# A change to a kernel

A Trainium2 kernel in raw Bass. Each change is traced through the code before it is run; then its result is given, and at the end why.

## The inputs

From the reference program:

~~~python
D_MODEL = 1024
BATCH = 1
SEQ = 256
DEPTH = 1
SSD_D_INNER = 1024
SSD_HEAD_DIM = 64
SSD_HEADS = SSD_D_INNER // SSD_HEAD_DIM
SSD_GROUPS = 2
SSD_STATE = 128
SSD_CONV = 4
SSD_CHUNK = 128
SSD_CONV_DIM = SSD_D_INNER + 2 * SSD_GROUPS * SSD_STATE
ATTN_HEAD_DIM = 128
ATTN_HEADS_PER_GROUP = 4
DILATED_GROUPS = ((128, 1), (512, 4), (2048, 16))
ATTN_HEADS = ATTN_HEADS_PER_GROUP * len(DILATED_GROUPS)
ATTN_WIDTH = ATTN_HEADS * ATTN_HEAD_DIM
ATTN_OUT_WIDTH = ATTN_HEADS_PER_GROUP * ATTN_HEAD_DIM
POOL_WINDOWS = (2, 4, 8, 16)
POOL_WIDTH = 1024
POOL_GROUP_WIDTH = POOL_WIDTH // len(POOL_WINDOWS)
N_BRANCHES = 3
D_FF = 4 * D_MODEL
EPS = 1e-6
IN_SIZES = (SSD_D_INNER, SSD_CONV_DIM, SSD_HEADS, ATTN_WIDTH, ATTN_WIDTH, ATTN_WIDTH, POOL_WIDTH, N_BRANCHES * D_MODEL)
IN_WIDTH = SSD_D_INNER + SSD_CONV_DIM + SSD_HEADS + 3 * ATTN_WIDTH + POOL_WIDTH + N_BRANCHES * D_MODEL
DEPTH_2 = 2
HEAD_DIM = 64
A_Q_HEADS = 8
A_KV_HEADS = 2
WINDOW = 128
N_BUCKETS = 32
def setup_inputs(seed=0):
    out = dict(first_inputs(seed))
    for name, value in second_inputs(seed + 1).items():
        if name != "x":
            out[name + "_2"] = value
    return out
def setup_inputs(seed=0):
    import zlib
    import numpy as np
    out = dict(_drawn_inputs(seed))
    spreads = {}
    factors = {'conv_b': 8.0,
     'd_skip': 6.009,
     'ssd_norm_w': 3.493,
     'q_norm_w': 7.292,
     'k_norm_w': 6.938,
     'pool_scale': 3.257,
     'rel_bias_2': 3.86,
     'norm_mix_w_2': 5.2,
     'norm_ffn_w_2': 6.277,
     'final_norm_w_2': 25.036,
     'attn_sinks_2': 48.611,
     'dn_norm_w_2': 8.0,
     'lru_conv_b_2': 39.894,
     'lru_gate_a_b_2': 200.0,
     'lru_gate_x_b_2': 64.0,
     'moe_router_b_2': 28.536}
    for name, (base, spread) in spreads.items():
        noise = np.random.default_rng([zlib.crc32(name.encode()), seed]).standard_normal(out[name].shape)
        drawn = base * np.exp(spread * noise) if base else spread * noise
        out[name] = jnp.asarray(drawn.astype(out[name].dtype))
    for name, factor in factors.items():
        out[name] = (out[name] * factor).astype(out[name].dtype)
    return out
~~~

## The kernel

This version passes the check below. Parts that the changes do not touch are left out, as marked.

~~~python
import math
from contextlib import ExitStack
import numpy as np
import concourse.bass as bass
from concourse import mybir
P = 128
F32 = mybir.dt.float32
F32R = mybir.dt.float32r
ACT = mybir.ActivationFunctionType
ALU = mybir.AluOpType
AX = mybir.AxisListType
D = 1024
S = 256
KT = D // P
TT = S // P
NEG = -1.0e30
# ... lines 17 to 23 left out
EXPERTS = 8
ROUNDS = TT * EXPERTS
# ... lines 26 to 35 left out
def constant_columns():
# ... lines 37 to 39 left out
    parts = {
# ... lines 41 to 47 left out
        "causal_neg": np.where(k <= m, 0.0, NEG),
        "causal64_neg": np.where((k <= m) & block, 0.0, NEG),
        "eps": np.full((P, 1), EPS),
# ... lines 51 to 56 stand in the diff
        if w == 1:
            parts["level1"] = -1.0 * (same & (m % 2 == 1) & (k % 2 == 0))
        else:
            parts[f"level{w}"] = same & (k % (2 * w) >= w) & (m % (2 * w) < w)
    for g, w in enumerate(POOL_WINDOWS):
        lag = m - k
        parts[f"pool_first{g}"] = ((lag >= 0) & (lag < w)) / np.minimum(m + 1.0, w) - (lag == 0)
# ... lines 64 to 106 left out
LATER_STAGES = ("ff1", "ff2", "ffn", "ffn_down", "cd_xy", "cd_y", "cd_sc", "cd_out")
# ... lines 108 to 110 left out
class Plan:
# ... lines 112 to 117 left out
    def add(self, name, chunks):
        self.stage[name] = (len(self.chunks), self.steps)
        for pieces, kt, n, steps in chunks:
            self.steps += steps
            per = PART // n
            first = len(self.parts)
            if name in SPLIT_STAGES:
                self.parts += [(len(self.chunks), k, min(k + per, kt)) for k in range(0, kt, per)]
            self.parts_of.append(range(first, len(self.parts)))
            self.chunks.append((pieces, kt, n, self.steps))
# ... lines 128 to 142 left out
    def down(name, a, rows, steps=1):
# ... lines 144 to 177 left out
    both = []
# ... lines 179 to 202 left out
    def __call__(self, ins, sem=None):
        sem = sem or self.step
# ... lines 205 to 207 left out
    def settle(self):
        self.eng.wait_ge(*self.last)
# ... lines 210 to 217 left out
XN, EG, EH, ES, ESEL, ELAST, EROW, EY, MO, FROW = 10240, 12288, 13312, 14336, 15360, 15616, 15872, 16128, 17152, 18176
EROWS = (9216, 11264)
GATE1, GATE2, GATE_LAST, LAST_AT, LAST_TMP = 400, 402, 404, 406, 408
# ... lines 221 to 230 left out
LOUT, LRAW, LX, LY, LB, LR, LI, LA = 0, 3072, 5248, 7296, 9344, 12416, 14464, 16512
# ... lines 232 to 242 left out
UNITS = 6
HALVES = 2 * RING + 1
SLAB = 3072
SLAB_PART = SLAB // 2
SUMS_AT = {2: 5, 4: 1}
def build(nc, w, consts_dram, const_at, out, scratch):
    with ExitStack() as ctx:
        def sb(name, *shape):
            return ctx.enter_context(nc.sbuf_tensor(name, [P, *shape], F32))
        sems = {}
        def sem(name):
            if name not in sems:
                sems[name] = ctx.enter_context(nc.semaphore(name))
            return sems[name]
# ... lines 257 to 260 left out
        gain = sb("gain", D)
        shift = sb("shift", 2, 2 * KT)
# ... lines 263 to 265 left out
        router = sb("router", KT, EXPERTS)
        small = sb("small", 640)
        rounds = ctx.enter_context(nc.sbuf_tensor("rounds", [P, 3 + 2 * TT], mybir.dt.int32))
        slot_of = sb("slot_of", TT, ROUNDS + 1)
        h_low = ctx.enter_context(nc.sbuf_tensor("h_low", [P, KT, S], F32R))
        with ExitStack() as early:
            part_high = early.enter_context(nc.sbuf_tensor("part_high", [P, HIGHS, PART], F32R))
            slab, ada, arena_t, ring, hT = (
                early.enter_context(nc.sbuf_tensor(name, [P, *shape], F32))
# ... lines 275 to 277 left out
        with ExitStack() as rounded:
            _, arena_split, ring_low, h_high = (
                rounded.enter_context(nc.sbuf_tensor(name, [P, *shape], F32R))
# ... lines 281 to 286 left out
        def split_sb(name, *shape):
            return ctx.enter_context(nc.sbuf_tensor(name, [P, *shape], F32R))
        HALF = SLOT // 2
        w_high, w_low = split_sb("w_high", 3, HALF), split_sb("w_low", 2, HALF)
        tokens_hl = split_sb("tokens_hl", 2, KT, P)
# ... lines 292 to 294 left out
        ps = ctx.enter_context(nc.psum_tensor("ps", [P, 8, 512], F32))
        A = alloc_views(arena_t)
        slab_a = A(SLAB_AT, 3, 2 * D)
        slab_b = slab[:].rearrange("p a n -> p (a n)").rearrange("p (a n) -> p a n", n=D)
        TABLES = {"pool": ("pool_first0", "dist00", POOL_AT), "dist": ("dist00", "bucket_line", DIST_AT)}
        def con(name):
            o, n = const_at[name]
            return consts[:, o:o + n]
        def table(name):
            first, _, at = TABLES[name[:4]]
# ... lines 305 to 317 left out
        ident, ones = con("ident"), con("ones")
        plan = make_plan(w)
        slopes = alibi_slopes(HEADS)
        SPREAD = {"dt_bias": (0, 16), "a_log": (16, 16), "d_skip": (32, 16), "attn_sinks_2": (48, 8),
                  "dn_a_log_2": (56, 8), "dn_dt_bias_2": (64, 8), "moe_router_b_2": (72, 8)}
        def spr(name):
            o, n = SPREAD[name]
            return spread[:, o:o + n]
        ssd_ident16, ssd_causal16 = (arena_t[:, SMASK + 64 * i:SMASK + 64 * i + 64].bitcast(mybir.dt.bfloat16)
                                     for i in range(2))
# ... lines 328 to 338 stand in the diff
        def cd_tile(x_, k):
            return cd_tiles(x_, k, k + 1)
# ... lines 341 to 346 left out
        lin_done = sem("lin_done")
# ... lines 348 to 352 left out
        def lin0(name):
            return plan.stage[name][1]
# ... lines 355 to 375 left out
        def _(sp):
# ... lines 377 to 389 left out
            for i, (pieces, kt, n, _) in enumerate(plan.chunks):
# ... lines 391 to 403 left out
                for name, stage in (("dist", "v"), ("pool", "pool_mix")):
                    if i == plan.stage[stage][0]:
                        first, end, at = TABLES[name]
# ... lines 407 to 412 left out
                if i == plan.stage["qkv_b"][0]:
                    skew = bass.AP(tensor=scratch.tensor, offset=127, ap=[[8 * 384 - 1, P], [384, 8], [1, 256]])
                    sp.wait_ge(lin_done, lin0("ff2") + 8)
                    sp.dma_start(A(T5_OFF, 8, 256), skew).then_inc(sem("bias_in"), 16)
                for off, src in pieces:
                    m = src.shape[1] * src.shape[2]
                    dst = ring[:, i % RING, off:off + m].rearrange("p (k n) -> p k n", n=src.shape[2])
                    sp.dma_start(dst, src).then_inc(w_landed[i % RING], 16)
# ... lines 421 to 430 left out
            def expert_weights(before, e, from_half=0):
                for m in range(from_half, E_STEPS):
                    sp.wait_ge(sem("low_ready"), e * E_STEPS + (before * E_STEPS + m - HALVES + 1))
                    expert_half(e, m)
            for m in range(2 * RING):
                if m % 2 == 0:
                    sp.wait_ge(lin_done, plan.chunks[len(plan.chunks) - RING + m // 2][3])
                expert_half(0, m)
            sp.wait_ge(sem("routed"), 1)
            expert_half(0, 2 * RING)
# ... lines 441 to 447 stand in the diff
                    expert_weights(EXPERTS, e)
            sp.end_ifs()
            for t in range(TT):
                for h in range(2):
                    sl = slice(h * 512, (h + 1) * 512)
                    sp.wait_ge(sem("x_final"), 2 * TT + 2 * t + h + 1)
                    sp.dma_start(out[0, t * P:(t + 1) * P, sl], A(EROWS[t], D)[:, sl]).then_inc(out_written, 16)
            sp.wait_ge(out_written, 16 * 2 * TT)
# ... lines 456 to 465 left out
        def _(pool):
            first = ada_w[0].rearrange("(p k) n -> p k n", p=P)
# ... lines 468 to 483 left out
            for u in range(1, UNITS):
                pool.wait_ge(sem("mod_summed"), 2 * u + 1)
# ... lines 486 to 491 left out
                for j in range(2 * KT):
# ... lines 493 to 495 left out
                    rows = ada_w[u // 2].rearrange("(p k) n -> p k n", p=P)[:, j // 2, c:c + SLAB_PART]
                    pool.dma_start(slab[:, j % 2, :], rows).then_inc(sem(f"slab_full{j % 2}"), 16)
                if u == 3:
# ... lines 499 to 503 left out
                    pool.wait_ge(sem("operand_ready"), OPERAND_READY["beta_decay"])
# ... lines 505 to 507 left out
                    for t in range(TT):
                        pool.wait_ge(sem("kv_copied"), 2 + t + 1)
                        nc.gpsimd.tensor_tensor(by_head(kdec[:, t, :]), by_head(kbg[:, t, :]), per_token(SEG + 16, t), ALU.mult
                                                ).then_inc(sem("kv_scaled"), 1)
# ... lines 512 to 524 stand in the diff
            G = nc.gpsimd
            def two(c):
                return small[:, c:c + 2]
            top = two(568), two(570)
            gate = two(GATE1), two(GATE2)
# ... lines 530 to 537 left out
            for j in range(2):
                L(G.tensor_copy(rounds[:, 2 + TT * j:2 + TT * j + TT], top[j]))
                L(G.tensor_scalar(in_last[j], back[j], 0.5, None, ALU.is_ge))
# ... lines 541 to 544 left out
            L(G.tensor_tensor(two(LAST_AT), back[0], back[1], ALU.add))
            L.settle()
# ... lines 547 to 553 stand in the diff
            for j in range(2):
                L(G.tensor_tensor(gate[j], gate[j], in_last[j], ALU.subtract))
            L(G.tensor_tensor(two(GATE_LAST), in_last[0], in_last[1], ALU.add))
            pool.wait_ge(sem("pool_moved"), 16)
            pool.dma_start(A(EROW, TT * P), last_slots.rearrange("(a n) -> a n", a=1).broadcast_to([P, TT * P])
# ... lines 559 to 586 left out
        def _(pe):
# ... lines 588 to 592 left out
            def h_ready(u, t, k):
                pe.wait_ge(sem("h_odd" if k % 2 else "h_even"), (u - 1) * KT + 4 * t + k // 2 + 1)
# ... lines 595 to 699 left out
                                pe.wait_ge(sem("mod_taken"), unit + 2)
# ... lines 701 to 713 left out
                            mm.then_inc(sem("down_out"), 1)
# ... lines 715 to 726 left out
                mm.then_inc(sem("mod_summed"), 1)
# ... lines 728 to 732 left out
                mm.then_inc(sem("mod_summed"), 1)
# ... lines 734 to 738 left out
                mm.then_inc(sem("mod_summed"), 1)
# ... lines 740 to 743 left out
                mm.then_inc(sem("mod_summed"), 1)
            def turn_token(u, t):
                src = A(XN_OF[u], TT, D)
                pe.wait_ge(sem("x_scaled"), TT * u + t + 1)
                for k in range(KT):
                    mm = pe.transpose(ps[:, 4 * t + k % 2, (k // 2) * P:(k // 2 + 1) * P], src[:, t, k * P:(k + 1) * P],
                                      ident)
                mm.then_inc(sem("h_turned"), 1)
            def stay_awake(bank, n):
                for _ in range(n):
                    pe.matmul(ps[:, bank, :], ident, consts[:, 0:512], start=True, stop=True)
            def turn_first(t):
                pe.wait_ge(sem("x_scaled"), t + 1)
                for k in range(KT):
                    mm = pe.transpose(first_turned(t, k), A(XN_OF[0], TT, D)[:, t, k * P:(k + 1) * P], ident)
                mm.then_inc(sem("h_turned"), 1)
# ... lines 760 to 763 left out
                    pe.wait_ge(sem("mod_taken"), u + 2)
# ... lines 765 to 772 left out
            pe.wait_ge(sem("operand_ready"), OPERAND_READY["line_lhs"])
# ... lines 774 to 914 left out
            pe.wait_ge(sem("operand_ready"), OPERAND_READY["dtA"])
            pe.matmul(ps[:, 5, 0:32], con("until"), small[:, 32:64], start=True, stop=True)
            pe.matmul(ps[:, 5, 32:48], con("after"), dtA[:, 0, :], start=True, stop=True).then_inc(sem("product_done"), 1)
# ... lines 918 to 942 left out
                pe.wait_ge(sem("operand_ready"), OPERAND_READY[f"y_normed{t}"])
# ... lines 944 to 946 left out
                mm.then_inc(sem("product_done"), 1)
# ... lines 948 to 956 left out
            mm.then_inc(sem("product_done"), 1)
# ... lines 958 to 965 left out
            mm.then_inc(sem("product_done"), 1)
            token_part("z", 0, 3, z0)
            pe.wait_ge(sem("operand_ready"), OPERAND_READY["xs_taken"])
            token_part("z", 1, 0, z1)
            pe.wait_ge(sem("operand_ready"), OPERAND_READY["ssd_inputs"])
# ... lines 971 to 974 left out
            mm.then_inc(sem("product_done"), 1)
# ... lines 976 to 982 left out
            mm.then_inc(sem("product_done"), 1)
# ... lines 984 to 993 left out
                        pe.wait_ge(sem("operand_ready"), OPERAND_READY["yoff_out"])
# ... lines 995 to 1006 left out
                pe.wait_ge(sem("operand_ready"), OPERAND_READY[f"mix_done{t}"])
# ... lines 1008 to 1010 left out
                mm.then_inc(sem("product_done"), 1)
# ... lines 1012 to 1025 left out
                    pe.wait_ge(sem("gain_out"), 1)
# ... lines 1027 to 1045 left out
            pe.wait_ge(sem("gain_out"), 2)
# ... lines 1047 to 1114 left out
            pe.wait_ge(sem("operand_ready"), OPERAND_READY["dn_g"])
# ... lines 1116 to 1138 left out
                mm.then_inc(sem("product_done"), 1)
# ... lines 1140 to 1179 left out
            pe.wait_ge(sem("operand_ready"), OPERAND_READY["kb"])
# ... lines 1181 to 1309 left out
                        mm.then_inc(sem("down_out"), 1)
# ... lines 1311 to 1317 left out
                        pe.wait_ge(sem("gain_out"), 3)
# ... lines 1319 to 1323 left out
            def lru_product(at, g0):
                wt = A(at, KT, P)
                pe.wait_ge(sem("tables_in"), 64)
                for g in range(g0, g0 + 4):
                    if g >= 4:
                        pe.wait_ge(sem("lru_gate"), 2 * (g - 3))
                    else:
                        pe.wait_ge(sem("vector2"), 1 + g // 2)
# ... lines 1332 to 1335 left out
                    mm.then_inc(sem("product_done"), 1)
            for c in range(7):
# ... lines 1338 to 1343 left out
                if c == 1:
                    pe.wait_ge(sem("gain_out"), 4)
                name, first = (("cd_xy", 0), ("cd_y", 3), ("cd_sc", 4))[(c >= 3) + (c >= 4)]
                feature_chunk(name, c - first, 2 * (c % 2) if c else 6, first_of=None if c else 4)
# ... lines 1348 to 1366 stand in the diff
            pe.matmul(ps[:, 1, 8:16], con("until"), mask[:, 1, :], start=False, stop=True).then_inc(sem("routed"), 1)
            pe.matmul(ps[:, 7, 0:8], ones, mask[:, 0, :], start=True, stop=False)
            pe.matmul(ps[:, 7, 0:8], ones, mask[:, 1, :], start=False, stop=True).then_inc(sem("routed"), 1)
            xn, hidden = A(XN, TT, D), A(EH, 2, 512)
# ... lines 1371 to 1383 left out
            def number_tokens():
                for t in range(TT):
                    mm = pe.matmul(ps[:, 4, 0:1], select[:, t, :], con("token_number")[:, t:t + 1], start=(t == 0),
                                   stop=(t == TT - 1))
                mm.then_inc(sem("routed"), 1)
            def turn_fetched():
                for k in range(KT):
                    mm = pe.transpose(ps[:, k // 4, (k % 4) * P:(k % 4 + 1) * P], xn[:, 0, k * P:(k + 1) * P], ident)
# ... lines 1392 to 1398 stand in the diff
                def last_product(m, acts, k0):
                    high, low = (a.rearrange("p (k n) -> p k n", n=D) for a in half_of(m)[1:])
                    pe.wait_ge(sem("high_ready"), i * E_STEPS + (m + 1))
                    for h in range(2):
                        sl = slice(h * 512, (h + 1) * 512)
# ... lines 1404 to 1428 left out
                        pe.wait_ge(sem("selected"), i + 2)
# ... lines 1430 to 1436 left out
                                pe.wait_ge(sem("tokens_low"), i * 2 + (half + 1))
# ... lines 1438 to 1456 left out
            pe.wait_ge(sem("tokens_low"), n_rounds * 2 + 2)
# ... lines 1458 to 1461 left out
                              start=True, stop=True).then_inc(sem("product_done"), 1)
        @block.scalar
        def _(act):
            L = Lane(act, sem("act_step"))
            eps = con("eps")
            def f(o, i, fn, s=None, **kw):
                L(nc.scalar.activation(o, i, fn, **kw), s)
            def copy(o, i, s=None):
                L(nc.scalar.copy(o, i), s)
# ... lines 1471 to 1476 left out
            def root_table():
                f(small[:, 630:631], eps, ACT.Sqrt)
            def half_squares(u, t, h):
                sl = slice(h * 512, (h + 1) * 512)
                ss, root = small[:, 626 + t:627 + t], small[:, 632 + t:633 + t]
                f(A(XN_OF[u], TT, D)[:, t, sl], x[:, t, sl], ACT.Square, accum_out=ss)
                L.settle()
                if h == 0:
                    f(root, ss, ACT.Identity, bias=eps, scale=1.0 / D)
                else:
                    f(root, ss, ACT.Sqrt, sem("norm_root"), bias=root, scale=1.0 / D)
                L.settle()
            def turned_odd(u, t, tiles=range(1, KT, 2)):
                dst = A(H_OF[u], KT, S) if u in H_OF else hT
                act.wait_ge(sem("h_turned"), TT * u + t + 1)
                for k in tiles:
                    f(dst[:, k, t * P:(t + 1) * P], ps[:, 4 * t + k % 2, (k // 2) * P:(k // 2 + 1) * P], ACT.Identity,
                      sem("h_odd"), scale=shift[:, u % 2, k:k + 1],
# ... lines 1495 to 1498 left out
            def norm_stage(u):
                root_table()
                act.wait_ge(sem("mod_taken"), u + 2)
                for t in range(TT):
                    for h in range(2):
                        if u not in H_OF and (t, h) == (1, 1):
                            turned_odd(u, 0)
                        act.wait_ge(sem("x_added"), 4 * (u - 1) + 2 * t + h + 1)
                        half_squares(u, t, h)
                if u in H_OF:
                    order = ((0, 1), (0, 3), (1, 1), 0, (1, 3), 1, (0, 5), (1, 5), 2, (0, 7), (1, 7), 3)
                    turned = 0
                    for step in order:
                        if step in range(4):
                            act.wait_ge(sem("h_odd"), (u - 1) * KT + turned)
                            act.wait_ge(sem("h_even"), (u - 1) * KT + 4 + step + 1)
                            h_high(u, step)
                        else:
                            turned_odd(u, step[0], step[1:])
                            turned += 1
                else:
                    turned_odd(u, 1)
                act.wait_ge(sem("mod_summed"), 2 * u + 3)
                copy(gain[:], ps[:, 2:4, :].rearrange("p a n -> p (a n)"), sem("gain_out"))
# ... lines 1523 to 1546 left out
                act.wait_ge(sem("mod_taken"), (r + 1) // 2)
# ... lines 1548 to 1570 left out
            act.wait_ge(sem("h_turned"), 2)
# ... lines 1572 to 1685 left out
            act.wait_ge(sem("product_done"), PRODUCT_DONE["acum_mm"])
# ... lines 1687 to 1710 left out
            act.wait_ge(sem("product_done"), PRODUCT_DONE["cb_mm"])
# ... lines 1712 to 1717 left out
            act.wait_ge(sem("product_done"), PRODUCT_DONE["state_mm"])
# ... lines 1719 to 1767 left out
                act.wait_ge(sem("product_done"), PRODUCT_DONE[f"y_turned{t}"])
# ... lines 1769 to 1780 left out
                act.wait_ge(sem("product_done"), PRODUCT_DONE[f"mix_turned{t}"])
# ... lines 1782 to 1834 left out
            def raw_copy(g):
                act.wait_ge(lin_done, lin0("qkv_b") + g + 1)
                copy(pair(raw, g)[:, :, 3:259], ps[:, g % 2, :].rearrange("p (a b) -> p a b", a=2), sem("ab_out1"))
# ... lines 1838 to 1887 left out
            act.wait_ge(sem("product_done"), PRODUCT_DONE["dn_gc"])
# ... lines 1889 to 1913 left out
            act.wait_ge(sem("product_done"), PRODUCT_DONE["dn_gcb"])
# ... lines 1915 to 1938 left out
            for ci in range(4):
# ... lines 1940 to 1944 left out
                if ci % 2:
                    L.settle()
                    f(A(DSQ + 512 * t, 512), o_[:, t, :], ACT.Square, sem("dn_osq"))
                    act.wait_ge(sem("operand_ready"), OPERAND_READY[f"dn_oss{t}"])
                    f(small[:, 448 + 8 * t:456 + 8 * t], small[:, 432 + 8 * t:440 + 8 * t], ACT.Sqrt, sem("act_params"),
                      bias=eps, scale=1.0 / 64)
# ... lines 1951 to 1981 left out
            def lru_sigmoid(name, ns):
                for n in ns:
                    act.wait_ge(sem("product_done"), PRODUCT_DONE[f"{name}{n // 2}"])
                    f(A(LR if name == "lru_a" else LI, KT, S)[:, n, :],
                      ps[:, 4 + n // 2, (n % 2) * S:(n % 2 + 1) * S], ACT.Sigmoid, sem("lru_gate"),
                      bias=col("lru_gate_a_b_2" if name == "lru_a" else "lru_gate_x_b_2", n))
# ... lines 1988 to 1990 left out
            for c in range(7):
# ... lines 1992 to 1994 left out
                if c == 4:
                    L.settle()
                    for n in range(KT):
                        f(A(LA, KT, S)[:, n, :], A(LR, KT, S)[:, n, :], ACT.Exp, sem("scalar2") if n == KT - 1 else None,
                          scale=small[:, 408 + n:409 + n])
# ... lines 2000 to 2009 left out
                    act.wait_ge(sem("vector2"), 3)
# ... lines 2011 to 2018 left out
                for j in range(2):
# ... lines 2020 to 2022 left out
                    if g < 4:
# ... lines 2024 to 2027 left out
                        for n in (2 * g, 2 * g + 1):
                            f(A(LX, KT, S)[:, n, :], raw[:, n, 0:S], ACT.Identity, sem("cd_out1") if n % 2 else None,
                              scale=col("lru_conv_w_2", n), bias=col("lru_conv_b_2", n))
# ... lines 2031 to 2038 left out
            cd_high(4, A(LH + 1536, 512), 6)
            feed(cd_out + 1)
# ... lines 2041 to 2052 stand in the diff
            def modulated(n, k):
                act.wait_ge(sem("gathered"), n)
                nc.scalar.activation(A(EG, KT, P)[:, k, :], ps[:, 0, k * P:(k + 1) * P], ACT.Identity,
                                     scale=shift[:, 1, k:k + 1], bias=shift[:, 1, KT + k:KT + k + 1])
# ... lines 2057 to 2067 stand in the diff
                    p = half_at(m)
                    landed = (16 * uses[p // 2] if half_landed[p] is w_landed[min(p // 2, RING - 1)] else 0)
                    act.wait_ge(half_landed[p], i * (16 * ROUND_USES) + (landed + 16 * (m // HALVES + 1)))
# ... lines 2071 to 2100 left out
                        f(root, ss, ACT.Sqrt, sem("norm_root"), bias=root, scale=1.0 / D)
                    L.settle()
        @block.vector
        def _(dve):
            L = Lane(dve, sem("dve_step"))
            V = nc.vector
            def tt(o, a, b, op, s=None):
                L(V.tensor_tensor(o, a, b, op), s)
            def ts(o, a, c1, op, c2=None, op2=None, s=None):
                if op2 is None:
                    L(V.tensor_scalar(o, a, c1, None, op), s)
                else:
                    L(V.tensor_scalar(o, a, c1, c2, op, op2), s)
            def stt(o, a, c, b, op, op2, s=None):
                L(V.scalar_tensor_tensor(out=o, in0=a, scalar=c, in1=b, op0=op, op1=op2), s)
            def copy(o, i, s=None):
                L(V.tensor_copy(o, i), s)
            def first_take(h):
                dve.wait_ge(sem("cols_out"), len(row_n))
                dve.wait_ge(sem("mod_summed"), h + 1)
                four, more = slice(4 * h, 4 * h + 4), KT + 4 * h
# ... lines 2122 to 2139 left out
                dve.wait_ge(sem("h_turned"), TT)
# ... lines 2141 to 2160 left out
                   A(REL_AT, 8)[0:33, :].unsqueeze(2).broadcast_to([33, 8, P]), ALU.mult, sem("operand_ready"))
# ... lines 2162 to 2205 left out
                dve.wait_ge(sem("mod_summed"), 2 * u + 2)
# ... lines 2207 to 2211 left out
                copy(shift[:, u % 2, KT:2 * KT], sums[:, 0:KT], sem("mod_taken"))
            def norm_rstd(u, t):
                dve.wait_ge(sem("norm_root"), TT * u + t + 1)
# ... lines 2215 to 2217 left out
                ts(A(XN_OF[u], TT, D)[:, t, :], x[:, t, :], small[:, 602 + t:603 + t], ALU.mult, s=sem("x_scaled"))
            def turned_even(u, t, tiles=range(0, KT, 2)):
                dst = A(H_OF[u], KT, S) if u in H_OF else hT
                dve.wait_ge(sem("h_turned"), TT * u + t + 1)
# ... lines 2222 to 2225 left out
                       s=sem("h_even"))
# ... lines 2227 to 2243 left out
            def residual(u, tmp, last, chunk=None, parts=()):
                def add(t, h):
                    sl = slice(h * 512, (h + 1) * 512)
                    if t + h < 2:
                        dve.wait_ge(sem("down_out"), 9 + 3 * (u - 1) + 2 * t + h + 1)
                    else:
                        dve.wait_ge(lin_done, last)
                    tt(tmp[:, t, sl], gain[:, sl], ps[:, 4 + 2 * t + h, :], ALU.mult)
                    L.settle()
                    tt(x[:, t, sl], x[:, t, sl], tmp[:, t, sl], ALU.add, sem("x_added"))
                def norm(t):
                    norm_rstd(u, t)
                    norm_apply(u, t)
                add(0, 0)
                add(0, 1)
                add(1, 0)
                if u in H_OF:
                    add(1, 1)
                    norm(0)
                    norm(1)
                    turned_even(u, 0)
                    turned_even(u, 1)
                    for r in range(4):
                        h_lows(u, (r,))
                        if r in parts:
                            feed(chunk, r, r + 1)
                else:
                    norm(0)
                    add(1, 1)
                    turned_even(u, 0)
                    norm(1)
                    turned_even(u, 1)
# ... lines 2276 to 2282 left out
                            dve.wait_ge(sem("down_out"), 3 * i + 2 * t + h + 1)
# ... lines 2284 to 2290 left out
                        tt(mix[:, t, :], mix[:, t, :], tmp[:, t, :], ALU.add, sem("operand_ready") if i == 2 else None)
# ... lines 2292 to 2839 left out
            for c in range(7):
# ... lines 2841 to 2870 left out
                else:
                    if c in (1, 2):
# ... lines 2873 to 2876 left out
                        L(V.memset(small[:, 638:639], 0.0), sem("vector2"))
# ... lines 2878 to 2893 left out
            feed(cd_out + 1, 3)
            for j in range(14, 16):
                slab_add(5, j)
            slabs_end()
            for i in range(2):
# ... lines 2899 to 2937 stand in the diff
                for t in range(TT):
                    ins = V.tensor_scalar(select[:, t, :], con("slot_number"), slot_of[:, t, bass.ds(i, 1)], None,
                                          ALU.is_equal)
                return ins
            build_selection(0).then_inc(sem("selected"), 1)
            dve.wait_ge(sem("routed"), 3)
            L(V.tensor_reduce(best[:, 0:1], ps[:, 7, 0:8], AX.X, ALU.max))
            L.settle()
            ts(best[:, 1:2], best[:, 0:1], P + 0.5, ALU.is_gt, 1.0 * EXPERTS, ALU.mult)
# ... lines 2947 to 2968 stand in the diff
                for k in tiles:
                    ins = V.tensor_scalar(gathered[:, k, :], ps[:, k // 4, (k % 4) * P:(k % 4 + 1) * P],
                                          shift[:, 1, k:k + 1], shift[:, 1, KT + k:KT + k + 1], ALU.mult, ALU.add)
                return ins
            def gathered_low(n, four):
                dve.wait_ge(sem("tokens_high"), n)
                V.tensor_tensor(tokens_hl[:, 1, four], A(EG, KT, P)[:, four], tokens_hl[:, 0, four].bitcast(F32),
                                ALU.subtract).then_inc(sem("tokens_low"), 1)
# ... lines 2977 to 2999 stand in the diff
                    dve.wait_ge(lin_done, i * E_STEPS + (plan.steps + 4 * f + 4))
                    if f >= 2:
# ... lines 3002 to 3004 left out
                for m in range(E_STEPS):
# ... lines 3006 to 3010 left out
                    V.tensor_tensor(low, whole, high.bitcast(F32), ALU.subtract).then_inc(sem("low_ready"), 1)
# ... lines 3012 to 3018 left out
                    if m == 12:
                        dve.wait_ge(sem("routed"), i + 4)
                        V.tensor_copy(rounds[:, 2 + 2 * TT:3 + 2 * TT], ps[:, 4, 0:1]).then_inc(sem("slot_tokens"), 1)
# ... lines 3022 to 3040 left out
            for t in range(TT):
                for h in range(2):
                    sl = slice(h * 512, (h + 1) * 512)
# ... lines 3044 to 3046 left out
            for t in range(TT):
# ... lines 3048 to 3050 left out
                for h in range(2):
                    sl = slice(h * 512, (h + 1) * 512)
# ... lines 3053 to 3079 left out
~~~

## The check

Each version is built for the chip and then run in the instruction-level simulator with its race detector on. The run must end, and the outputs must be finite and agree with the reference within bounds. A version can fail by a data race, a semaphore race, a deadlock, NaN or inf, wrong values, a read of memory that it has not written, or a refusal by the build. The simulator fills memory that was never written with NaN and refuses most reads of bytes that still belong to an earlier tile.

## Change 1, to the kernel above

~~~diff
--- before.py
+++ after.py
@@ -51,6 +51,9 @@
         "eight_down": np.tile(8.0 - np.arange(8), (P, 1)),
         "slot_number": np.tile(np.arange(P) * 1.0, (P, 1)),
         "token_number": np.arange(P)[:, None] + P * np.arange(TT)[None, :],
+        "earlier": np.tile((np.arange(8)[:, None] < np.arange(8)[None, :]).reshape(1, 64), (P, 1)),
+        "first_rank": np.tile(np.arange(8) - 7.0, (P, 1)),
+        "second_rank": np.tile(np.arange(8) - 5.0, (P, 1)),
     }
     for w in LEVELS:
         same = (k // (2 * w)) == (m // (2 * w))
@@ -328,11 +331,14 @@
         ident16, causal16 = (arena_t[:, DMASK + 64 * i:DMASK + 64 * i + 64].bitcast(mybir.dt.bfloat16) for i in range(2))
         OPERAND_READY = {name: i + 1 for i, name in enumerate((
             "line_lhs", "dtA", "xs_taken", "ssd_inputs", "yoff_out", "y_normed0", "y_normed1", "mix_done0", "mix_done1",
-            "dn_g", "beta_decay", "kb", "dn_oss0", "dn_oss1"))}
+            "dn_g", "beta_decay", "kb", "dn_oss0", "dn_oss1", "router_bias"))}
         PRODUCT_DONE = {name: i + 1 for i, name in enumerate((
             "acum_mm", "xs_turned", "cb_mm", "state_mm", "yoff_mm", "y_turned0", "y_turned1",
             "mix_turned0", "mix_turned1", "dn_gc", "dn_beta", "dn_gcb", *(f"lru_{x_}{g}" for x_ in "ax" for g in range(4)),
-            *(f"last_{t}{h}" for t in range(TT) for h in range(2))))}
+            "router_shift", *(f"last_{t}{h}" for t in range(TT) for h in range(2))))}
+        VECTOR2 = {name: i + 1 for i, name in enumerate((
+            "conv0", "conv1", "lru_neg", "token_root0", "token_root1", "chosen", "margin", "rounds", "rows"))}
+        ROUTER_W, ROUTER_T, ROUTER_B, GREATER, RANK = MO + 64, MO + 128, MO + 200, MO + 256, MO + 400
         def cd_tiles(x_, k0, k1):
             off = ((LR if k0 < KT else LOUT) + k0 * S) if x_ == 0 else (LX + k0 * S if k0 < KT else LOW_SC + (k0 - KT) * S)
             return AR(off, (k1 - k0) * S)
@@ -441,7 +447,7 @@
             expert_weights(0, 0, HALVES)
             with sp.Fori(1, EXPERTS) as e:
                 expert_weights(0, e)
-            sp.wait_ge(sem("vector2"), 6)
+            sp.wait_ge(sem("vector2"), VECTOR2["rounds"])
             more = sp.value_load(rounds[0:1, 1:2], min_val=0, max_val=EXPERTS)
             with sp.If(more > 0):
                 with sp.Fori(0, EXPERTS) as e:
@@ -512,13 +518,14 @@
                         pool.wait_ge(sem("kv_scaled"), 2 * t + 1)
                         nc.gpsimd.tensor_tensor(by_head(kbg[:, t, :]), by_head(kbg[:, t, :]), per_token(SBG, t), ALU.mult
                                                 ).then_inc(sem("kv_scaled"), 1)
-            four = slice(0, 4)
-            pool.wait_ge(sem("gathered_ready"), 1)
-            nc.gpsimd.tensor_copy(tokens_hl[:, 0, four], A(EG, KT, P)[:, four]).then_inc(sem("tokens_high"), 1)
-            pool.wait_ge(sem("tokens_high"), 1)
-            nc.gpsimd.tensor_tensor(tokens_hl[:, 1, four], A(EG, KT, P)[:, four], tokens_hl[:, 0, four].bitcast(F32),
-                                    ALU.subtract).then_inc(sem("tokens_low"), 1)
-            pool.wait_ge(sem("vector2"), 6)
+            for n in range(2):
+                four = slice(4 * n, 4 * n + 4)
+                pool.wait_ge(sem("gathered_ready"), n + 1)
+                nc.gpsimd.tensor_copy(tokens_hl[:, 0, four], A(EG, KT, P)[:, four]).then_inc(sem("tokens_high"), 1)
+                pool.wait_ge(sem("tokens_high"), n + 1)
+                nc.gpsimd.tensor_tensor(tokens_hl[:, 1, four], A(EG, KT, P)[:, four], tokens_hl[:, 0, four].bitcast(F32),
+                                        ALU.subtract).then_inc(sem("tokens_low"), 1)
+            pool.wait_ge(sem("vector2"), VECTOR2["rows"])
             n_rounds = pool.value_load(rounds[0:1, 0:1], min_val=EXPERTS, max_val=ROUNDS)
             slot_token = rounds[:, 2 + 2 * TT:3 + 2 * TT].bitcast(mybir.dt.uint32)
             L = Lane(pool, sem("pool_step"))
@@ -547,7 +554,7 @@
             L(G.tensor_scalar(two(LAST_AT), two(LAST_AT), -1.0, None, ALU.add))
             L.settle()
             pool.dma_start(last_slots.rearrange("(p t) -> p t", t=TT), two(LAST_AT)).then_inc(sem("pool_moved"), 16)
-            pool.wait_ge(sem("vector2"), 7)
+            pool.wait_ge(sem("scalar2"), 5)
             for j in range(2):
                 L(G.tensor_tensor(in_last[j], in_last[j], gate[j], ALU.mult))
             L.settle()
@@ -1348,19 +1355,27 @@
             pe.wait_ge(sem("lru_gate"), 16)
             down_parts("cd_out", 3, cd_tile, lambda k: pe.wait_ge(sem("pair_split"), PAIRS0["cd"] + k // 2 + 1), 5)
             pe.wait_ge(sem("mod_taken"), 7)
+            def turn_raw(t, h):
+                pe.wait_ge(sem("x_added"), 16 + 2 * t + h + 1)
+                for k in range(4 * h, 4 * h + 4):
+                    mm = pe.transpose(ps[:, 4 * t + h, (k % 4) * P:(k % 4 + 1) * P], x[:, t, k * P:(k + 1) * P], ident)
+                mm.then_inc(sem("h_turned"), 1)
+            def router_logits(t):
+                for k in range(KT):
+                    pe.wait_ge(sem("h_even" if t else "h_odd"), 4 * KT + 1 + k // 4)
+                    mm = pe.matmul(ps[:, 6, t * 8:(t + 1) * 8], hT[:, k, t * P:(t + 1) * P], A(ROUTER_W, KT, EXPERTS)[:, k, :],
+                                   start=(k == 0), stop=(k == KT - 1))
+                return mm
+            turn_raw(0, 0)
+            turn_raw(0, 1)
+            turn_raw(1, 0)
+            turn_raw(1, 1)
+            pe.wait_ge(sem("operand_ready"), OPERAND_READY["router_bias"])
+            pe.matmul(ps[:, 7, 16:24], ones, A(ROUTER_B, EXPERTS), start=True, stop=True).then_inc(sem("product_done"), 1)
+            router_logits(0)
+            router_logits(1).then_inc(sem("routed"), 1)
             modulation_gain()
-            turn_token(5, 0)
-            for t in range(TT):
-                for k in range(KT):
-                    if (t, k) == (0, 4):
-                        stay_awake(7, 2)
-                        turn_token(5, 1)
-                    h_ready(5, t, k)
-                    mm = pe.matmul(ps[:, 6, t * 8:(t + 1) * 8], hT[:, k, t * P:(t + 1) * P], router[:, k, :],
-                                   start=(k == 0), stop=(k == KT - 1))
-            mm.then_inc(sem("routed"), 1)
-            stay_awake(7, 2)
-            pe.wait_ge(sem("vector2"), 4)
+            pe.wait_ge(sem("vector2"), VECTOR2["chosen"])
             mask = A(MO, TT, EXPERTS)
             pe.matmul(ps[:, 1, 0:8], con("until"), mask[:, 0, :], start=True, stop=True)
             pe.matmul(ps[:, 1, 8:16], ones, mask[:, 0, :], start=True, stop=False)
@@ -1392,7 +1407,7 @@
                 mm.then_inc(sem("gathered"), 1)
             pe.wait_ge(sem("selected"), 1)
             gather(sem("gathered"))
-            pe.wait_ge(sem("vector2"), 6)
+            pe.wait_ge(sem("vector2"), VECTOR2["rounds"])
             pe.wait_ge(sem("gain_out"), 5)
             n_rounds = pe.value_load(rounds[0:1, 0:1], min_val=EXPERTS, max_val=ROUNDS)
             with pe.Fori(0, n_rounds) as i:
@@ -2041,12 +2056,28 @@
             for i in range(2):
                 cd_high(5, A(LB + 2048 + 512 * i, 512), 8 + 2 * i)
             feed(cd_out + 2)
-            norm_stage(5)
+            root_table()
+            def raw_copy(h):
+                act.wait_ge(sem("h_turned"), TT * 5 + h + 1)
+                copy(hT[:, 4 * h:4 * h + 4, 0:P], ps[:, h, :].rearrange("p (k n) -> p k n", n=P), sem("h_odd"))
+            act.wait_ge(sem("mod_taken"), 7)
+            for t, h in ((0, 0), (0, 1), (1, 0), (1, 1)):
+                if (t, h) == (1, 1):
+                    raw_copy(0)
+                    raw_copy(1)
+                act.wait_ge(sem("x_added"), 16 + 2 * t + h + 1)
+                half_squares(5, t, h)
+            for t in range(TT):
+                act.wait_ge(sem("vector2"), VECTOR2[f"token_root{t}"])
+                f(A(XN, TT, D)[:, t, :], x[:, t, :], ACT.Copy, sem("x_scaled"), scale=small[:, 602 + t:603 + t])
+            f(small[:, 630:631], eps, ACT.Sigmoid)
             act.wait_ge(sem("x_scaled"), TT * 6)
             act.dma_start(token_rows.rearrange("(t p) n -> p t n", p=P), A(XN, TT, D)).then_inc(sem("rows_moved"), 16)
-            act.wait_ge(sem("vector2"), 5)
-            for t in range(TT):
-                f(small[:, 500 + t:501 + t], small[:, 502 + t:503 + t], ACT.Exp, sem("scalar2"))
+            act.wait_ge(sem("mod_summed"), 13)
+            copy(gain[:], ps[:, 2:4, :].rearrange("p a n -> p (a n)"), sem("gain_out"))
+            act.wait_ge(sem("vector2"), VECTOR2["margin"])
+            f(small[:, GATE1:GATE1 + 2], small[:, 502:504], ACT.Sigmoid, sem("scalar2"), scale=-1.0)
+            f(small[:, GATE2:GATE2 + 2], small[:, 502:504], ACT.Sigmoid, sem("scalar2"))
             def gathered_high(n):
                 act.wait_ge(sem("gathered_ready"), n)
                 nc.scalar.copy(tokens_hl[:, 0], A(EG, KT, P)).then_inc(sem("tokens_high"), 1)
@@ -2057,11 +2088,15 @@
             def store_output(block, copied):
                 act.wait_ge(sem("expert_out"), copied)
                 act.dma_start(expert_rows[bass.ds(block * P, P), :], A(EY, D)).then_inc(sem("rows_moved"), 16)
-            act.wait_ge(sem("vector2"), 6)
+            act.wait_ge(sem("vector2"), VECTOR2["rounds"])
             n_rounds = act.value_load(rounds[0:1, 0:1], min_val=EXPERTS, max_val=ROUNDS)
             act.wait_ge(sem("rows_moved"), 32)
             act.dma_start(A(FROW, D), w["final_norm_w_2"].rearrange("(a n) -> a n", a=1).broadcast_to([P, D])
                           ).then_inc(sem("rows_moved"), 16)
+            act.wait_ge(sem("gathered"), 2)
+            for k in range(4, KT):
+                f(A(EG, KT, P)[:, k, :], ps[:, 1, (k - 4) * P:(k - 3) * P], ACT.Identity,
+                  sem("gathered_ready") if k == KT - 1 else None, scale=shift[:, 1, k:k + 1], bias=shift[:, 1, KT + k:KT + k + 1])
             with act.Fori(0, n_rounds) as i:
                 for m in range(E_STEPS):
                     whole, high, _ = half_of(m)
@@ -2899,39 +2934,82 @@
                 cd_low(i + 5, flat(yd[:, 2 * i:2 * i + 2, :]), 8 + 2 * i)
             feed(cd_out + 2)
             modulation_take(5, col("norm_ffn_w_2", 8, 8))
-            residual(5, A(LI, TT, D), lin0("cd_out") + 6)
-            dve.wait_ge(sem("routed"), 1)
+            by_expert = lambda c: shift[:, 1, c:c + KT].unsqueeze(2).broadcast_to([P, KT, EXPERTS])
+            L.settle()
+            tt(A(ROUTER_W, KT, EXPERTS), router[:], by_expert(0), ALU.mult)
+            tt(A(ROUTER_T, KT, EXPERTS), router[:], by_expert(KT), ALU.mult)
+            L.settle()
+            bias = A(ROUTER_B, EXPERTS)
+            L(V.tensor_reduce(bias, A(ROUTER_T, KT, EXPERTS).rearrange("p k e -> p e k"), AX.X, ALU.add))
+            L.settle()
+            tt(bias[0:1], bias[0:1], spr("moe_router_b_2")[0:1], ALU.add, sem("operand_ready"))
+            tmp = A(LI, TT, D)
+            def add(t, h):
+                sl = slice(h * 512, (h + 1) * 512)
+                if t + h < 2:
+                    dve.wait_ge(sem("down_out"), 9 + 3 * 4 + 2 * t + h + 1)
+                else:
+                    dve.wait_ge(lin_done, lin0("cd_out") + 6)
+                tt(tmp[:, t, sl], gain[:, sl], ps[:, 4 + 2 * t + h, :], ALU.mult)
+                L.settle()
+                tt(x[:, t, sl], x[:, t, sl], tmp[:, t, sl], ALU.add, sem("x_added"))
+            def token_root(t):
+                dve.wait_ge(sem("norm_root"), TT * 5 + t + 1)
+                L(V.reciprocal(small[:, 602 + t:603 + t], small[:, 632 + t:633 + t]), sem("vector2"))
+            add(0, 0)
+            add(0, 1)
+            add(1, 0)
+            token_root(0)
+            add(1, 1)
+            for h in range(2):
+                dve.wait_ge(sem("h_turned"), TT * 5 + 2 + h + 1)
+                copy(hT[:, 4 * h:4 * h + 4, P:2 * P], ps[:, 4 + h, :].rearrange("p (k n) -> p k n", n=P), sem("h_even"))
+            token_root(1)
+            dve.wait_ge(sem("product_done"), PRODUCT_DONE["router_shift"])
+            copy(bias, ps[:, 7, 16:24])
+            L.settle()
             lg = small[:, 504:520].rearrange("p (t e) -> p t e", t=2)
-            eq = small[:, 520:536].rearrange("p (t e) -> p t e", t=2)
-            rank = con("eight_down").unsqueeze(1).broadcast_to([P, 2, 8])
+            spare = small[:, 520:536].rearrange("p (t e) -> p t e", t=2)
             pick = [small[:, 536 + 16 * i:552 + 16 * i].rearrange("p (t e) -> p t e", t=2) for i in range(2)]
             top, best = [small[:, 568 + 2 * i:570 + 2 * i] for i in range(2)], small[:, 572:574]
-            tt(lg, ps[:, 6, 0:16].rearrange("p (t e) -> p t e", t=2),
-               spr("moe_router_b_2").unsqueeze(1).broadcast_to([P, 2, 8]), ALU.add)
-            L.settle()
-            for i in range(2):
-                L(V.tensor_reduce(top[i], lg, AX.X, ALU.max))
-                L.settle()
-                for t in range(TT):
-                    stt(eq[:, t, :], lg[:, t, :], top[i][:, t:t + 1], con("eight_down"), ALU.is_equal, ALU.mult)
-                L.settle()
-                L(V.tensor_reduce(best, eq, AX.X, ALU.max))
-                L.settle()
-                tt(pick[i], eq, best.unsqueeze(2).broadcast_to([P, 2, 8]), ALU.is_equal)
-                L.settle()
-                if i == 0:
-                    stt(lg, pick[0], 2.0 * NEG, lg, ALU.mult, ALU.add)
-                    L.settle()
+            both = lambda name: con(name).unsqueeze(1).broadcast_to([P, TT, EXPERTS])
+            dve.wait_ge(sem("routed"), 1)
+            for t in range(TT):
+                stt(lg[:, t, :], ps[:, 6, 8 * t:8 * t + 8], small[:, 602 + t:603 + t], bias, ALU.mult, ALU.add)
+            L.settle()
+            greater = A(GREATER, TT, EXPERTS, EXPERTS)
+            pairs = [P, TT, EXPERTS, EXPERTS]
+            tt(greater, lg.unsqueeze(3).broadcast_to(pairs), lg.unsqueeze(2).broadcast_to(pairs), ALU.is_ge)
+            L.settle()
+            tt(greater, greater, con("earlier").rearrange("p (a b) -> p a b", b=EXPERTS).unsqueeze(1).broadcast_to(pairs),
+               ALU.mult)
+            L.settle()
+            ahead, behind = (A(RANK + 16 * i, TT, EXPERTS) for i in range(2))
+            L(V.tensor_reduce(ahead, greater.rearrange("p t a b -> p t b a"), AX.X, ALU.add))
+            L(V.tensor_reduce(behind, greater, AX.X, ALU.add))
+            L.settle()
+            tt(ahead, ahead, behind, ALU.subtract)
+            L.settle()
             mask = A(MO, TT, EXPERTS)
-            tt(mask, pick[0], pick[1], ALU.add, sem("vector2"))
+            tt(mask, ahead, both("second_rank"), ALU.is_lt, sem("vector2"))
+            tt(pick[0], ahead, both("first_rank"), ALU.is_equal)
+            L(V.memset(slot_of[:, :, ROUNDS:], -1.0))
+            L(V.tensor_reduce(top[0], lg, AX.X, ALU.max))
+            L.settle()
+            tt(pick[1], mask, pick[0], ALU.subtract)
+            ts(spare, mask, -1.0, ALU.add, NEG, ALU.mult)
+            L.settle()
+            tt(lg, lg, spare, ALU.add)
+            L.settle()
+            L(V.tensor_reduce(top[1], lg, AX.X, ALU.min))
+            L.settle()
             tt(small[:, 502:504], top[1], top[0], ALU.subtract, sem("vector2"))
-            L(V.memset(slot_of[:, :, ROUNDS:], -1.0))
             dve.wait_ge(sem("routed"), 2)
             ranks = ps[:, 1, 0:16].rearrange("p (t e) -> p t e", t=2)
-            tt(lg, ranks, mask, ALU.mult)
+            tt(spare, ranks, mask, ALU.mult)
             L.settle()
             for r in range(TT):
-                ts(slot_of[:, :, r * EXPERTS:(r + 1) * EXPERTS], lg, -1.0 - P * r, ALU.add)
+                ts(slot_of[:, :, r * EXPERTS:(r + 1) * EXPERTS], spare, -1.0 - P * r, ALU.add)
             L.settle()
             select = A(ESEL, TT, P)
             def build_selection(i):
@@ -2947,22 +3025,17 @@
             L.settle()
             ts(best[:, 0:1], best[:, 1:2], 1.0 * EXPERTS, ALU.add)
             L.settle()
-            copy(rounds[:, 0:2], best)
-            over = A(MO + 64, TT, EXPERTS)
-            ts(over, lg, P + 0.5, ALU.is_gt, 1.0 * (EXPERTS - 1) * P, ALU.mult)
-            L.settle()
-            tt(over, over, lg, ALU.add)
-            L.settle()
-            stt(over, rank, -1.0 * P, over, ALU.mult, ALU.add)
+            copy(rounds[:, 0:2], best, sem("vector2"))
+            over = A(RANK + 32, TT, EXPERTS)
+            ts(over, spare, P + 0.5, ALU.is_gt, 1.0 * (EXPERTS - 1) * P, ALU.mult)
+            L.settle()
+            tt(over, over, spare, ALU.add)
+            L.settle()
+            stt(over, both("eight_down"), -1.0 * P, over, ALU.mult, ALU.add)
             L.settle()
             for j in range(2):
                 tt(pick[j], pick[j], over, ALU.mult)
-                L.settle()
-                L(V.tensor_reduce(top[j], pick[j], AX.X, ALU.add))
-                L.settle()
-                ts(top[j], top[j], (EXPERTS + 1.0) * P - 1.0, ALU.add)
-            L.settle()
-            L(V.memset(small[:, 638:639], 0.0), sem("vector2"))
+            L.settle()
             gathered = A(EG, KT, P)
             def modulate(n, tiles):
                 dve.wait_ge(sem("gathered"), n)
@@ -2977,23 +3050,15 @@
             def copy_half(h):
                 sl = slice(h * 512, (h + 1) * 512)
                 V.tensor_tensor(A(EY, D)[:, sl], ps[:, 4 + h, :], gain[:, sl], ALU.mult).then_inc(sem("expert_out"), 1)
+            modulate(1, range(0, 4)).then_inc(sem("gathered_ready"), 1)
+            for j in range(2):
+                L(V.tensor_reduce(top[j], pick[j], AX.X, ALU.add))
+            L.settle()
+            for j in range(2):
+                ts(top[j], top[j], (EXPERTS + 1.0) * P - 1.0, ALU.add)
+            L.settle()
+            L(V.memset(small[:, 638:639], 0.0), sem("vector2"))
             n_rounds = dve.value_load(rounds[0:1, 0:1], min_val=EXPERTS, max_val=ROUNDS)
-            for h in range(2):
-                modulate(h + 1, range(4 * h, 4 * h + 4)).then_inc(sem("gathered_ready"), 1)
-            first, second = small[:, GATE1:GATE1 + 2], small[:, GATE2:GATE2 + 2]
-            e = small[:, 500:502]
-            dve.wait_ge(sem("scalar2"), 5)
-            ts(first, e, 1.0, ALU.add)
-            L.settle()
-            L(V.reciprocal(first, first))
-            L.settle()
-            tt(second, e, first, ALU.mult, sem("vector2"))
-            dve.wait_ge(sem("gathered_ready"), 2)
-            dve.wait_ge(sem("tokens_low"), 1)
-            V.tensor_copy(tokens_hl[:, 0, 4:8], gathered[:, 4:8]).then_inc(sem("tokens_high"), 1)
-            dve.wait_ge(sem("tokens_high"), 2)
-            V.tensor_tensor(tokens_hl[:, 1, 4:8], gathered[:, 4:8], tokens_hl[:, 0, 4:8].bitcast(F32), ALU.subtract
-                            ).then_inc(sem("tokens_low"), 1)
             with dve.Fori(0, n_rounds) as i:
                 def hidden_product(f):
                     dve.wait_ge(sem("moe_silu"), i * GU + (f + 1))
~~~

### Trace

1. Hunks in order.
- Constants: adds `earlier` (64 columns), `first_rank` and `second_rank`.
- Names: `router_bias` becomes operand_ready 15, `router_shift` enters PRODUCT_DONE after the lru names, and VECTOR2 numbers nine events. Arena offsets are ROUTER_W 17216, ROUTER_T 17280, ROUTER_B 17352, GREATER 17408 and RANK 17552.
- SP waits for VECTOR2["rounds"]. Pool splits both token halves, then waits for "rows", and takes the gates after scalar2 5.
- PE: `turn_raw` into banks 0, 1, 4, 5; a shift product into bank 7; logits in bank 6; `modulation_gain` later; `turn_token(5, ...)` removed.
- ACT: raw copies to hT, XN by ACT Copy, sigmoid gates, and modulation of tiles 4 to 7 incrementing `gathered_ready`.
- DVE: router scaling, adds, new ranking, and modulation of tiles 0 to 3 only.

2. Counts of vector2. The base is 3. `token_root(0)` and `token_root(1)` give 4 and 5, the mask 6, the margin 7, `copy(rounds...)` 8 and the memset 9. All match VECTOR2. For scalar2, the old wait of 5 followed two Exp increments, so the base is 3; the two Sigmoids give 4 and 5, and Pool's wait covers both gate pairs.

3. Counts of h_turned. Stages 0 to 4 leave 10. The four `turn_raw` calls give 11 to 14. ACT waits for 11 and 12 (banks 0 and 1), DVE for 13 and 14 (banks 4 and 5). Before this, h_odd and h_even stand at 32; the logits wait `4 * KT + 1 + k // 4` is 33 for k 0 to 3 and 34 for k 4 to 7, matching two copies each.

4. PSUM banks. Does `turn_raw(1, 0)` overwrite a down product in bank 4? It waits for x_added 19, after DVE has read banks 4, 5 and 6. `turn_raw(1, 1)` waits for 20, after bank 7 was read, so the shift product in bank 7 and the logits in bank 6 follow their readers. The later write of `ps[:, 7, 0:8]` follows "chosen", behind DVE's settled `copy(bias, ps[:, 7, 16:24])`. Banks hold.

5. Deadlock at the adds. `token_root(0)` needs norm_root 11, which needs x_added 18, already issued. ACT's raw copies need h_turned 12, which needs x_added 18. `token_root(1)` needs norm_root 12, which needs x_added 20 from `add(1, 1)`, issued before it. No cycle.

6. Values. Logits become rstd · Σ x·scale·W plus Σ shift·W plus the bias. The bias enters on partition 0 only and the `ones` product spreads the sum, so it counts once. For expert b, ahead counts earlier a with lg[a] >= lg[b]; behind counts later ones it beats or ties. Ahead minus behind is rank minus (7 − b). Rank 0 gives b − 7, which is `first_rank`; rank below 2 gives a value under b − 5, which is `second_rank`. The top value is the maximum; adding `(mask - 1) * NEG` gives +1e30 outside the mask, so the minimum is the second. With d the second minus the first, sigmoid(−d) is 1/(1+e^d) and sigmoid(d) is e^d/(1+e^d). Values agree.

7. Arena. GREATER ends at 17536, RANK uses 17552 to 17600, and FROW starts at 18176. These lie inside LA (16512 to 18560), and ROUTER_W is written before cd_out ends. LOW_SC and the last LA readers are in left-out lines, so this stays open and carries no weight.

8. XN changes writer. Formerly DVE wrote it in `norm_apply`, and PE waited for x_scaled in `turn_token(5, t)`. Now ACT writes it: `f(A(XN, TT, D)[:, t, :], x[:, t, :], ACT.Copy, sem("x_scaled"), ...)`. PE reads `xn = A(XN, TT, D)` in `gather(sem("gathered"))`. What orders the two? ACT's own x_scaled wait covers only its DMA.

9. PE's printed waits from `turn_raw` up to the gather: x_added 17 to 20, operand_ready 15, h_odd and h_even 34, vector2 6, selected 1. The `selected` increment comes from DVE, whose last wait on ACT is norm_root 12, also before those writes; its later waits are product_done, routed 1 and routed 2, all from PE. ACT's first later signal towards PE is gain_out 5, and PE waits for it only after the gather: `gather(...)`, `pe.wait_ge(sem("vector2"), VECTOR2["rounds"])`, `pe.wait_ge(sem("gain_out"), 5)`. The architecture page of the Trainium skill says engines run in parallel and meet only through semaphores. The old `selected` wait sufficed when DVE itself wrote XN; it no longer does. The bodies of `gather` and `modulation_gain` are left out; no printed line supplies the missing x_scaled wait. This is an unordered SBUF write and read.

10. `gathered_ready`. Value 1 used to mean DVE finished tiles 0 to 3 and value 2 tiles 4 to 7, both on DVE. Now DVE increments after `modulate(1, range(0, 4))` and ACT after k = 7. ACT needs vector2 8, rows_moved 32 and gathered 2; DVE, past vector2 8, still runs the `over` arithmetic before modulating. Neither waits for the other. Pool's `pool.wait_ge(sem("gathered_ready"), 1)` can therefore be met by ACT's increment, after which Pool copies `A(EG, KT, P)[:, 0:4]` that DVE may not have written. This second fault is a semaphore race with a data race behind it. Pool's wait for 2 is sound, as it needs both.

11. Remaining places. The gain copy waits for mod_summed 13, which PE issues after x_added 20, so DVE's gain reads are over. DVE reads bank 0 and ACT bank 1 in the modulation, so they do not collide. ACT Copy with a per-partition scale fits the engine's affine form. x_scaled 11 and 12 come from ACT after every earlier waiter passed.

12. Weighing. Two missing orders stand: XN between ACT and the PE gather, and the shared `gathered_ready`. The first gather comes earlier than the Pool wait, and its lack of order does not depend on timing. The forecast is a data race on XN first, with the semaphore race on `gathered_ready` as the close alternative, should a left-out line of `gather` wait for x_scaled.

Verdict before the run: it fails with a data race (chance of passing: 7 in 100).

### Result

The version failed with a data race.

~~~text
RaceCondition: Single-core race (core 0)
READ(arena) without proper synchronization with prior op WRITE(arena) which is Activation instruction #830, but this READ is only synchronized with Activation instructions through #829.
Prior Instruction I-11356 : ACT Activation wait:S[vector2]>=4 out=[dt.float32@arena_set+10240:[[19968, 128], [1, 1024]]] in=[dt.float32@x_set:[[2048, 128], [1, 1024]], 0, dt.float32@small_set+602:[[640, 128], [1, 1]], 0] func=ActivationFunctionType.Copy  update:S[x_scaled]++1
Current Instruction I-8877 :  PE Matmult wait:S[selected]>=1 out=[dt.float32@ps_set:[[4096, 128], [1, 128]]] in=[dt.float32@arena_set+15360:[[19968, 128], [1, 128]], dt.float32@arena_set+10240:[[19968, 128], [1, 128]]] start_tensor_calc=True stop_tensor_calc=False tile_size=(128, 128) tile_position=(0, 0) 
~~~

## Trying a fix

Steps 8 and 9 found it: PE I-8877, the gather's first product, reads `arena_set+10240` (XN) after `selected` 1 only, which covers Activation through #829, while #830 writes those bytes. Step 10's shared `gathered_ready` is mended too, by ordering ACT's increment behind DVE's.

~~~diff
--- before.py
+++ after.py
@@ -1407,4 +1407,5 @@
                 mm.then_inc(sem("gathered"), 1)
             pe.wait_ge(sem("selected"), 1)
+            pe.wait_ge(sem("x_scaled"), TT * 6)
             gather(sem("gathered"))
             pe.wait_ge(sem("vector2"), VECTOR2["rounds"])
@@ -2095,4 +2096,5 @@
                           ).then_inc(sem("rows_moved"), 16)
             act.wait_ge(sem("gathered"), 2)
+            act.wait_ge(sem("gathered_ready"), 1)
             for k in range(4, KT):
                 f(A(EG, KT, P)[:, k, :], ps[:, 1, (k - 4) * P:(k - 3) * P], ACT.Identity,
~~~

`x_scaled` reaches 12 only after both ACT copies into XN, and ACT reaches them without needing the gather, so PE's wait closes the race without a cycle. ACT's wait makes `gathered_ready` 1 mean DVE's tiles 0 to 3 and 2 mean ACT's tiles; DVE's first modulation needs only PE. The risk is a later fault in the expert loop, whose left-out waits may rely on the old writers of EG and `tokens_hl`. A pass is more likely than not. Chance of passing: 76 in 100.

The patched version passed the check.

The pass bears out the `x_scaled` wait as a cure for the XN race; the patched version was not run on a chip. The `gathered_ready` wait fits the printed lines, but no run tested it alone. Standing before the loop, it gives up the overlap of ACT's tiles 4 to 7 with DVE's tiles 0 to 3; it could stand just before the incrementing k = 7. The forecast's risk rested on left-out loop waits.

## Why change 1 failed

Engines run in parallel and are ordered only by semaphores, as the Trainium skill's architecture page says. Before the change DVE wrote XN itself, ahead of its `selected` increment, and PE also waited for `x_scaled` in `turn_token(5, t)`. For the second fault, which the trace found and no run reported, the rule is that a wait for a count that either of two unordered increments can meet does not tell whose increment met it. A chip could gather stale XN bytes, though the ranking on DVE may often hide it (not run).

The trace in hindsight. The forecast of a data race on XN was right, and steps 8 and 9 decided it. The counts of steps 2 and 3 hold on a recount. The message settles the doubt about the left-out bodies of `gather` and `modulation_gain`: neither orders the read. The arena overlay in step 7 rested on left-out lines and was left open; the patched version shows no fault there in the simulator. The second fault, in step 10, was never reported because the run stopped earlier.

To carry over. When a buffer's producer moves to another engine, check for each reader that some semaphore chain starts on the new producer's write, on a later compute instruction of its engine or on a drain behind the write, and ends in a wait before the read. A removed block may have held the wait that did this. When two engines come to increment one counting semaphore, check for each count waited for that every increment which the wait is not meant to count is ordered after the wait, or after the increments that it counts.
